# Output tail: next pair's row-block sums moved from GpSimd to the Vector engine, post-norm and residual refused into a pre-scaled form, last row block rescheduled

A Trainium2 kernel in raw Bass, reviewed for correctness before it was run.

## The reference

~~~python
import math
import jax, jax.numpy as jnp
from jax import lax
import numpy as np
D_MODEL = 1024
BATCH = 1
SEQ = 1024
DEPTH = 1
MIX_WIDTH = D_MODEL // 2
HG_KEY_DIM = 128
HG_HEADS = MIX_WIDTH // HG_KEY_DIM
HG_VAL_DIM = MIX_WIDTH // HG_HEADS
HG_KEY_WIDTH = HG_HEADS * HG_KEY_DIM
HG_WIDTH = HG_HEADS * HG_VAL_DIM
HG_CHUNK = 64
DIFF_HEAD_DIM = 64
DIFF_HEADS = MIX_WIDTH // (2 * DIFF_HEAD_DIM)
DIFF_QK_WIDTH = DIFF_HEADS * 2 * DIFF_HEAD_DIM
DIFF_V_WIDTH = DIFF_HEADS * 2 * DIFF_HEAD_DIM
Q_BLOCK = 128
IN_WIDTH = 2 * HG_KEY_WIDTH + 2 * HG_WIDTH + 2 * DIFF_QK_WIDTH + 2 * DIFF_V_WIDTH + 2 * D_MODEL
RMS_EPS = 1e-6
kernel_name = "hybrid_hgrn2_diffattn_gated_block"
def rms_norm(x, gain):
    xf = x.astype(jnp.float32)
    xf = xf * lax.rsqrt(jnp.mean(xf * xf, axis=-1, keepdims=True) + RMS_EPS)
    return (xf * gain.astype(jnp.float32)).astype(x.dtype)
def hgrn2_chunked(q, k, v, log_f):
    B, S, H, DK = q.shape
    DV = v.shape[-1]
    N = S // HG_CHUNK
    def to_chunks(t):
        return t.reshape(B, N, HG_CHUNK, H, t.shape[-1]).transpose(1, 0, 3, 2, 4)
    qc, kc, vc, gc = to_chunks(q), to_chunks(k), to_chunks(v), to_chunks(log_f)
    bc = jnp.cumsum(gc, axis=3)
    causal = jnp.tril(jnp.ones((HG_CHUNK, HG_CHUNK), dtype=bool))[:, :, None]
    def step(state, inp):
        qt, kt, vt, bt = inp
        o_inter = jnp.einsum('bhtd,bhde->bhte', qt * jnp.exp(bt), state)
        rel = bt[:, :, :, None, :] - bt[:, :, None, :, :]
        decay = jnp.exp(jnp.where(causal, rel, -jnp.inf))
        scores = jnp.einsum('bhtd,bhtsd,bhsd->bhts', qt, decay, kt)
        o = o_inter + jnp.einsum('bhts,bhse->bhte', scores, vt)
        b_last = bt[:, :, -1:, :]
        state = (jnp.exp(b_last[:, :, 0, :])[..., None] * state
                 + jnp.einsum('bhsd,bhse->bhde', kt * jnp.exp(b_last - bt), vt))
        return state, o
    state0 = jnp.zeros((B, H, DK, DV), jnp.float32)
    _, o = lax.scan(step, state0, (qc, kc, vc, bc))
    return o.transpose(1, 0, 3, 2, 4).reshape(B, S, H, DV)
def diff_attention(q, k, v, lam):
    B, S, H, _, DH = q.shape
    NB = S // Q_BLOCK
    qb = (q.astype(jnp.float32) * (DH ** -0.5)).reshape(B, NB, Q_BLOCK, H, 2, DH).transpose(1, 0, 3, 4, 2, 5)
    kt = k.astype(jnp.float32).transpose(0, 2, 3, 1, 4)
    vt = v.astype(jnp.float32).transpose(0, 2, 1, 3)
    kpos = jnp.arange(S)
    def one_block(args):
        q_blk, blk = args
        s = jnp.einsum('bhjqd,bhjkd->bhjqk', q_blk, kt)
        qpos = blk * Q_BLOCK + jnp.arange(Q_BLOCK)
        mask = kpos[None, :] <= qpos[:, None]
        p = jax.nn.softmax(jnp.where(mask, s, -jnp.inf), axis=-1)
        a = p[:, :, 0] - lam * p[:, :, 1]
        return jnp.einsum('bhqk,bhke->bhqe', a, vt)
    o = lax.map(one_block, (qb, jnp.arange(NB)))
    return o.transpose(1, 0, 3, 2, 4).reshape(B, S, H, 2 * DH)
def setup_inputs(seed: int = 0) -> dict:
    key = jax.random.key(seed)
    ks = jax.random.split(key, 20)
    f32 = jnp.float32
    n = lambda k, shape, s: jax.random.normal(k, shape, f32) * s
    return {
        "x": n(ks[0], (BATCH, SEQ, D_MODEL), 1.0),
        "c": n(ks[1], (BATCH, D_MODEL), 1.0),
        "w_ada": n(ks[2], (DEPTH, D_MODEL, 3 * D_MODEL), D_MODEL ** -0.5),
        "b_ada": n(ks[3], (DEPTH, 3 * D_MODEL), 0.01),
        "g_pre": 1.0 + n(ks[4], (DEPTH, D_MODEL), 0.02),
        "g_post": 1.0 + n(ks[5], (DEPTH, D_MODEL), 0.02),
        "w_in": n(ks[6], (DEPTH, D_MODEL, IN_WIDTH), D_MODEL ** -0.5),
        "lb_logits": n(ks[7], (DEPTH + 1, HG_KEY_WIDTH), 0.5),
        "hg_norm_gain": 1.0 + n(ks[8], (DEPTH, HG_WIDTH), 0.02),
        "lambda_q1": n(ks[9], (DEPTH, DIFF_HEAD_DIM), 0.1),
        "lambda_k1": n(ks[10], (DEPTH, DIFF_HEAD_DIM), 0.1),
        "lambda_q2": n(ks[11], (DEPTH, DIFF_HEAD_DIM), 0.1),
        "lambda_k2": n(ks[12], (DEPTH, DIFF_HEAD_DIM), 0.1),
        "diff_norm_gain": 1.0 + n(ks[13], (DEPTH, DIFF_V_WIDTH), 0.02),
        "w_branch_a": n(ks[14], (DEPTH, HG_WIDTH, D_MODEL), HG_WIDTH ** -0.5),
        "w_branch_b": n(ks[15], (DEPTH, DIFF_V_WIDTH, D_MODEL), DIFF_V_WIDTH ** -0.5),
        "w_out": n(ks[16], (DEPTH, D_MODEL, D_MODEL), D_MODEL ** -0.5),
    }
def reference(x, c, w_ada, b_ada, g_pre, g_post, w_in, lb_logits, hg_norm_gain,
              lambda_q1, lambda_k1, lambda_q2, lambda_k2, diff_norm_gain,
              w_branch_a, w_branch_b, w_out):
    B, S, _ = x.shape
    f32 = jnp.float32
    split_sizes = [HG_KEY_WIDTH, HG_KEY_WIDTH, HG_WIDTH, HG_WIDTH,
                   DIFF_QK_WIDTH, DIFF_QK_WIDTH, DIFF_V_WIDTH, DIFF_V_WIDTH,
                   D_MODEL, D_MODEL]
    split_idx = [int(v) for v in np.cumsum(split_sizes)[:-1]]
    lb_all = jnp.cumsum(jax.nn.softmax(lb_logits.astype(f32), axis=0), axis=0)
    for l in range(DEPTH):
        mod = jax.nn.silu(c) @ w_ada[l] + b_ada[l]
        shift, scale, gate = jnp.split(mod, 3, axis=-1)
        h = rms_norm(x, g_pre[l]) * (1.0 + scale[:, None, :]) + shift[:, None, :]
        proj = h @ w_in[l]
        hq, hf, hi, hg, dq, dk, dv, dg, ma, mb = jnp.split(proj, split_idx, axis=-1)
        lb = lb_all[l].reshape(HG_HEADS, HG_KEY_DIM)
        log_lb, log_1m_lb = jnp.log(lb), jnp.log1p(-lb)
        fz = hf.reshape(B, S, HG_HEADS, HG_KEY_DIM).astype(f32)
        log_f = jnp.logaddexp(log_lb, log_1m_lb + jax.nn.log_sigmoid(fz))
        k_in = jnp.exp(log_1m_lb + jax.nn.log_sigmoid(-fz))
        o_a = hgrn2_chunked(hq.reshape(B, S, HG_HEADS, HG_KEY_DIM).astype(f32), k_in,
                            hi.reshape(B, S, HG_HEADS, HG_VAL_DIM).astype(f32), log_f)
        o_a = rms_norm(o_a, hg_norm_gain[l].reshape(HG_HEADS, HG_VAL_DIM))
        o_a = o_a.reshape(B, S, HG_WIDTH).astype(x.dtype) * jax.nn.silu(hg)
        lam_init = 0.8 - 0.6 * math.exp(-0.3 * l)
        lam = (jnp.exp(jnp.sum(lambda_q1[l].astype(f32) * lambda_k1[l].astype(f32)))
               - jnp.exp(jnp.sum(lambda_q2[l].astype(f32) * lambda_k2[l].astype(f32))) + lam_init)
        o_b = diff_attention(dq.reshape(B, S, DIFF_HEADS, 2, DIFF_HEAD_DIM),
                             dk.reshape(B, S, DIFF_HEADS, 2, DIFF_HEAD_DIM),
                             dv.reshape(B, S, DIFF_HEADS, 2 * DIFF_HEAD_DIM), lam)
        o_b = rms_norm(o_b, diff_norm_gain[l].reshape(DIFF_HEADS, 2 * DIFF_HEAD_DIM)) * (1.0 - lam_init)
        o_b = o_b.reshape(B, S, DIFF_V_WIDTH).astype(x.dtype) * jax.nn.silu(dg)
        y = jax.nn.sigmoid(ma) * (o_a @ w_branch_a[l]) + jax.nn.sigmoid(mb) * (o_b @ w_branch_b[l])
        y = y @ w_out[l]
        x = x + gate[:, None, :] * rms_norm(y, g_post[l])
    return x
_drawn_inputs = setup_inputs
def setup_inputs(seed=0):
    import zlib
    import numpy as np
    out = dict(_drawn_inputs(seed))
    spreads = {}
    factors = {'b_ada': 3.826,
     'g_pre': 3.243,
     'g_post': 13.595,
     'hg_norm_gain': 31.342,
     'lambda_q1': 27.691,
     'lambda_k1': 41.558,
     'lambda_k2': 37.352,
     'diff_norm_gain': 38.007,
     'lambda_q2': 8.0}
    for name, (base, spread) in spreads.items():
        noise = np.random.default_rng([zlib.crc32(name.encode()), seed]).standard_normal(out[name].shape)
        drawn = base * np.exp(spread * noise) if base else spread * noise
        out[name] = __import__('jax').numpy.asarray(drawn.astype(out[name].dtype))
    for name, factor in factors.items():
        out[name] = (out[name] * factor).astype(out[name].dtype)
    return out
~~~

## The kernel before

This version passed the check below.

Parts that the change does not touch are left out, as marked.

~~~python
from contextlib import ExitStack
import numpy as np
import concourse.bass as bass
from concourse import mybir
ALU = mybir.AluOpType
ACT = mybir.ActivationFunctionType
AX_X = mybir.AxisListType.X
F32 = mybir.dt.float32
F32R = mybir.dt.float32r
I32 = mybir.dt.int32
P = 128
D = 1024
S = 1024
KT = D // P
NT = S // P
HALF = 512
HEADS = 4
MIX = 512
LEVELS = [1, 2, 4, 8, 16, 32, 64]
EPS = 1e-6
LAM_INIT = 0.8 - 0.6 * 1.0
NEG = -1e30
BIG = 2.0 ** 64
DOWN = 2.0 ** -8
UP = 2.0 ** 16
RS = 2.0 ** -12
OVER = P / (RS * 2.0 ** 128)
RS_HALF = 2.0 ** -6
SCRATCH = 1024
BASE = {"q": 0, "f": 512, "i": 1024, "hg": 1536, "dq": 2048, "dk": 2560, "dv": 3072, "dg": 3584,
        "ma": 4096, "mb": 5120}
PAIRS = [("f", "q"), ("i", "hg"), ("dv", "dq"), ("dk", "dg")]
GROUPS = 4 * (HEADS + 2)
PROD = 7
STEPS = GROUPS * PROD
ROUND = 4 * PROD
PAIRS_OUT = NT // 2
END = STEPS + PAIRS_OUT * PROD
M1, M2, M6, M5, M7, M3, M4 = range(PROD)
COPIED = (M1, M6, M5, M4)
ADDED = (M2, M7, M3)
# ... lines 42 to 64 left out
SLOTS = 2 * STEPS
ROUND_SLOTS = 2 * ROUND
ROWS = [7, 6, 5, 4, 3, 2, 1, 0]
QK_AT = [2, 7, 12, 17, 22, 27, 32, 36]
EXP_AT = [4, 9, 14, 19, 24, 29, 34, 37]
COMB_AT = [6, 11, 16, 21, 26, 31, 35, 39]
TR_AT = [(8, 9), (13, 14), (18, 19), (23, 24), (28,), (33,), (37,), (41,)]
PV_AT = [11, 16, 21, 26, 30, 35, 39, 43]
DVT_AT = (0, 3)
SSB_AT = (34, 50)
CLIPB_AT, SQB_AT, OVERB_AT, ROOTB_AT, FINB_AT = (30, 45), (31, 46), (42, 51), (45, 53), (46, 54)
GATEB_AT, MULB_AT = (10, 13), (11, 14)
F_AT = (10, 13)
LEV_AT = [18, 23, 28, 32, 37, 41, 45, 48]
VT_AT, KT_AT, ST_AT, O_AT, SSA_AT = (21, 26), (50, 51), (53, 54), (56, 57), (61, 63)
CLIPA_AT, SQA_AT, OVERA_AT, ROOTA_AT, FINA_AT = (58, 59), (59, 60), (63, 70), (73, 73), (75, 76)
GATEA_AT, MULA_AT = (25, 28), (26, 29)
GATEA_0, MULA_0 = (30, 33), (31, 34)
SUM_HIGH_AT = {16: M6, 20: M5, 24: M7, 28: M4}
SUM_LOW_AT = {17: M6, 21: M5, 26: M7, 30: M4}
EVICT_AT = {19: (2, 0), 23: (2, 1), 27: (3, 0), 29: (3, 1)}
PIECES = [(0, 2), (2, 4), (4, 8)]
# ... lines 87 to 110 left out
ORDER = [u for m in range(SLOTS) for u in units(m)]
AT = {u: n for n, u in enumerate(ORDER)}
BANK_Y = {"ssa": "act", "pv": "act", "kt": "act", "o": "act", "lev": "dve", "st": "dve"}
BANK_X = {"tr": "act", "vt": "act", "dvt": "act", "ssb": "act"}
# ... lines 115 to 124 left out
Y_ALL_ACT = sum(BANK_Y.get(u[0]) == "act" for u in ORDER)
Y_ALL_DVE = sum(BANK_Y.get(u[0]) == "dve" for u in ORDER)
X_ALL = sum(u[0] in BANK_X for u in ORDER)
# ... lines 128 to 130 left out
def build(nc, x, c, w_ada, b_ada, g_pre, g_post, w_in, lb_logits, hg_norm_gain, lambda_q1, lambda_k1,
          lambda_q2, lambda_k2, diff_norm_gain, w_branch_a, w_branch_b, w_out, out):
    ctx = ExitStack()
    with ctx:
        BLOCK = 4096
        START = SCRATCH + 128
# ... lines 137 to 141 left out
        ADA_AT = [[8 + kk / 2 for kk in range(KT)], [12 + kk / 2 for kk in range(KT)],
# ... lines 143 to 180 left out
        Y_AT = [36, 38, 40, 41, 43, 37, 39, 42]
        y = [block_at(f"y{m}", Y_AT[m]) for m in range(KT)]
        y_all = block_at("y_all", 44, 8)
        sb = [y_all[:, m * S:(m + 1) * S] for m in range(KT)]
        o_raw = [[block_at(f"o_raw{b}{h}", (0, 12)[b] + h) for h in range(HEADS)] for b in range(2)]
        o_hi = [block_at(f"o_hi{b}", (4, 16)[b], 4, F32R) for b in range(2)]
        o_lo = [block_at(f"o_lo{b}", (8, 20)[b], 4, F32R) for b in range(2)]
        wb_raw = [block_at(f"wb_raw{z}", 28 + z / 2, 0.5) for z in range(2)]
        wb_hi = [block_at(f"wb_hi{z}", 29 + z / 2, 0.5, F32R) for z in range(2)]
        wb_lo = [block_at(f"wb_lo{z}", 52 + z / 2, 0.5, F32R) for z in range(2)]
        wo_12 = block_at("wo_12", 24, 2)
        wo_22 = block_at("wo_22", 30, 2)
        y_sum = block_at("y_sum", 29, 0.5)
        gp_row = block_at("gp_row", 53)
        sq_o = block_at("sq_o", 28)
        rows_o = [[block_at(f"rows_o{z}{j}", 36 + 2 * z + j) for j in range(2)] for z in range(2)]
        res = [block_at(f"res{n}", 40 + n) for n in range(4)]
        small_at = [START + 54 * BLOCK + 2048]
        def small(name, n, dt=F32):
            t = nc.alloc_sbuf_tensor_at(name, [P, n], dt, offset=small_at[0])
            small_at[0] += 4 * ((n + 7) // 8 * 8)
            return t
        ident = small("ident", P)
        causal = small("causal", P)
        ones = small("ones", P)
        cols = small("cols", 256)
        masks = [small(f"mask{n}", 64) for n in range(len(LEVELS) - 1)]
        used = [0]
        def col(n):
            used[0] += n
            return cols[:, used[0] - n:used[0]]
        c_col, b_mod, b_gate = col(KT), col(2 * KT), col(KT)
        pre_col, post_col = col(KT), col(KT)
        gain_a, gain_b, lb_raw = col(HEADS), col(HEADS), col(2 * HEADS)
        VECS = used[0]
        vec_cols = cols[:, 0:VECS]
        c_sig, c_silu, gate_col = col(KT), col(KT), col(KT)
        mod_b, mod_1, mod_s = col(KT), col(KT), col(KT)
        mod_both = cols[:, used[0] - 3 * KT:used[0] - KT].rearrange("p (z e) -> p z e", z=2)
        b_both = b_mod.rearrange("p (z e) -> p z e", z=2)
        lb_diff, lb, one_less_lb = col(HEADS), col(HEADS), col(HEADS)
        ss_x, r_x = col(NT), col(NT)
        f64_, f128_ = col(16), col(8)
        lam_sum, lam_exp, neg_lam = col(2), col(2), col(1)
        mx, nm, den, rden, c1 = col(2), col(4), col(4), col(2), col(1)
        ss_o, r_o, t_o = col(NT), col(NT), col(1)
        assert used[0] <= 256
        o_dram = [nc.dram_tensor(f"o_kept{b}", [HEADS, P, S], F32).ap() for b in "ab"]
        pj = [ctx.enter_context(nc.psum_tensor(f"pj{n}", [P, HALF], F32)) for n in range(2)]
        sp = ctx.enter_context(nc.psum_tensor("sp", [P, 2, 1024], F32))
        bx = ctx.enter_context(nc.psum_tensor("bx", [P, HALF], F32))
        by = ctx.enter_context(nc.psum_tensor("by", [P, HALF], F32))
        def sem(name):
            return ctx.enter_context(nc.semaphore(name))
        s_small = sem("s_small")
        s_vect = sem("s_vect")
        s_vec = sem("s_vec")
        s_lam = sem("s_lam")
# ... lines 239 to 297 left out
        s_bro = sem("s_bro")
        s_ysum = sem("s_ysum")
        s_wo = [sem(f"s_wo{n}") for n in range(4)]
        s_agl = [sem(f"s_agl{n}") for n in range(4)]
        s_agd = sem("s_agd")
        s_gpr = sem("s_gpr")
        s_gps = sem("s_gps")
        s_gp = sem("s_gp")
        s_gb = sem("s_gb")
        s_y2s = sem("s_y2s")
        s_ro = sem("s_ro")
        s_rsqo = sem("s_rsqo")
        s_y2f = sem("s_y2f")
        s_xr = [sem(f"s_xr{n}") for n in range(4)]
        s_fin, s_finp = sem("s_fin"), sem("s_finp")
        s_out = [sem(f"s_out{n}") for n in range(2)]
        w_in_v = w_in[0].rearrange("(k p) n -> p k n", p=P)
        x_v = x[0]
        out_v = out[0]
        nc_ok = nc.allow_non_contiguous_dma(reason="columns of small vectors")
        ctx.enter_context(nc_ok)
        block = ctx.enter_context(nc.Block())
        mod_bank = sp[:, 1, HALF:2 * HALF]
        br_banks = [by, bx, sp[:, 1, 0:HALF], sp[:, 1, HALF:2 * HALF]]
        first_banks = [[by[:, :], bx[:, :]], [pj[0][:, :], pj[1][:, :]],
                       [sp[:, 0, 0:HALF], sp[:, 0, HALF:2 * HALF]], [sp[:, 1, 0:HALF], mod_bank]]
        XT_BANKS = [0, 1, 2, 3, 4, 5, 6, 0, 4, 5, 6, 4, 5, 6, 4, 5]
# ... lines 325 to 327 left out
        def home(g, j, half):
# ... lines 329 to 331 left out
            return part(buf, half)
        def y_tile(j, kh, t):
            v = y_all[:, :].rearrange("p (k n) -> p k n", k=KT)
            return v[:, 4 * kh:4 * kh + 4, (t + 4 * j) * P:(t + 4 * j + 1) * P]
        def in_four(t):
            return t.rearrange("p (k n) -> p k n", k=4)
        def y_free(eng, e):
# ... lines 339 to 346 left out
        def _(sp_):
            def load_w(g):
                for m in range(4):
# ... lines 350 to 352 left out
                    sp_.dma_start(w_raw[g % 2][m][:, :].rearrange("p (k n) -> p k n", k=4),
                                  w_in_v[:, 4 * kh:4 * kh + 4, base:base + P]).then_inc(s_wq[g % 2][m], 16)
            def load_wb(m):
                b, mm = divmod(m, KT)
# ... lines 357 to 359 left out
                sp_.dma_start(wb_raw[m % 2][:, :].rearrange("p (k n) -> p k n", k=HEADS),
                              src[:, :, mm * P:(mm + 1) * P]).then_inc(s_wb[m % 2], 16)
            def load_half(g, kh):
                for j in range(2):
                    name, n = tile_of(g, j)
                    base = BASE[name] + P * n
                    sp_.dma_start(w_raw[g][2 * j + kh][:, :].rearrange("p (k n) -> p k n", k=4),
                                  w_in_v[:, 4 * kh:4 * kh + 4, base:base + P]).then_inc(s_wq[g][2 * j + kh], 16)
            w_mod = w_ada[0, :, 0:2 * D].rearrange("k (z f) -> k z f", z=2)
            for half in range(2):
# ... lines 370 to 382 left out
            for g in range(2, GROUPS):
                sp_.wait_ge(s_wlo, 6 if g == 2 else use(PROD * (g - 1)))
                load_w(g)
                if g == 3:
# ... lines 387 to 401 left out
            for b in range(2):
                sp_.wait_ge(s_kept[b], 16 * HEADS)
            sp_.wait_ge(s_wlo, use(PROD * (GROUPS - 1)))
            load_wb(0)
            load_wb(1)
            sp_.wait_ge(s_proj, use(STEPS - PROD + M1) + 1)
            for h in range(HEADS):
                sp_.dma_start(o_raw[0][h][:, :], o_dram[0][h]).then_inc(s_or[0], 16)
            sp_.wait_ge(s_proj, use(STEPS - PROD + M5) + 1)
            for h in range(HEADS):
                sp_.dma_start(o_raw[1][h][:, :], o_dram[1][h]).then_inc(s_or[1], 16)
            def load_wo(n, dst, kh, nh):
                src = w_out[0, kh * HALF:(kh + 1) * HALF, nh * HALF:(nh + 1) * HALF].rearrange("(k p) n -> p k n", p=P)
                sp_.dma_start(in_four(dst[:, :]), src).then_inc(s_wo[n], 16)
            def load_res(i):
                t, j = divmod(i, 2)
                sp_.dma_start(res[i % 4][:, :], x_v[(t + 4 * j) * P:(t + 4 * j + 1) * P, :]).then_inc(s_xr[i % 4], 16)
            sp_.wait_ge(s_olo[0], HEADS)
            load_wo(0, b_raw[M1], 0, 0)
            for m in range(2, 2 * KT):
                load_wb(m)
                if m == 2:
                    sp_.wait_ge(s_proj, use(STEPS - 1) + 1)
                    load_wo(1, wo_12, 0, 1)
                if m == 3:
                    sp_.wait_ge(s_wlo, use(STEPS - 1) + 1)
                    load_wo(2, wo_22, 1, 1)
                if m == 10:
                    sp_.wait_ge(s_unit["br"], 16)
                    load_wo(3, b_raw[M2], 1, 0)
            sp_.wait_ge(s_ysum, 2 * KT)
            for i in range(4):
                load_res(i)
            for i in range(NT - 1):
                t, j = divmod(i, 2)
                sp_.wait_ge(s_fin, i + 1)
                sp_.dma_start(out_v[(t + 4 * j) * P:(t + 4 * j + 1) * P, :], rows_o[t % 2][j][:, :]).then_inc(s_out[t % 2], 16)
                if i + 4 < NT:
                    load_res(i + 4)
            last = rows_o[1][1]
            sp_.wait_ge(s_fin, NT)
            sp_.dma_start(out_v[(NT - 1) * P:NT * P, HALF:D], part(last, 1)).then_inc(s_out[1], 16)
            sp_.wait_ge(s_finp, 1)
            sp_.dma_start(out_v[(NT - 1) * P:NT * P, 0:HALF], part(last, 0)).then_inc(s_out[1], 16)
            sp_.wait_ge(s_out[0], 16 * NT // 2)
            sp_.wait_ge(s_out[1], 16 * NT // 2 + 16)
        N_IDENT = 10 + 1
        N_CONST = 10 + 2 + 6 + 6
        @block.gpsimd
        def _(pool):
            def select(view, pattern, base, mult, fill, op=ALU.is_ge):
                pool.affine_select(out=view, in_=view, compare_op=op, fill=fill, base=base,
                                   pattern=pattern, channel_multiplier=mult).then_inc(s_const, 1)
                done[0] += 1
            done = [0]
# ... lines 457 to 467 left out
            sums = [0]
            def combine(dst, a, b, op):
                if sums[0]:
                    pool.wait_ge(s_wsum, sums[0])
                pool.tensor_tensor(dst[:, :], a[:, :], b[:, :], op).then_inc(s_wsum, 1)
                sums[0] += 1
                pool.wait_ge(s_wsum, sums[0])
            def ring_free(v):
                if v >= 4:
# ... lines 477 to 479 left out
            def low(v, g, raw):
# ... lines 481 to 484 left out
                pool.tensor_tensor(w_lo[slot(v)][:, :], raw[:, :], w_hi[slot(v)][:, :].bitcast(F32),
                                   ALU.subtract).then_inc(s_wlo, 1)
            def split(v, g, raw):
                if not high_on_act(g):
# ... lines 489 to 494 left out
            def weights(g, m):
# ... lines 496 to 505 left out
                elif m == M6:
                    s2 = w_sum[slot(v)]
                    pool.wait_ge(s_wq[g % 2][3], 16 * (g // 2 + 1))
                    pool.wait_ge(s_wlo, v)
                    combine(a12, a12, a22, ALU.subtract)
                    ring_free(v)
# ... lines 512 to 521 left out
            for v in range(8):
                kh, j = divmod(v, 4)
                ring_free(v)
                pool.wait_ge(s_wq[j // 2][2 * (j % 2) + kh], 16)
                split(v, 0, w_raw[j // 2][2 * (j % 2) + kh])
            first_sum(2)
# ... lines 528 to 532 left out
            def wb_low(m):
# ... lines 534 to 537 left out
                pool.tensor_tensor(wb_lo[z][:, :], wb_raw[z][:, :], wb_hi[z][:, :].bitcast(F32),
                                   ALU.subtract).then_inc(s_wblo, 1)
            for m in range(2 * KT):
                wb_low(m)
            def combine_y(dst, a, b, op):
                pool.wait_ge(s_wsum, sums[0])
                pool.tensor_tensor(dst, a, b, op).then_inc(s_wsum, 1)
                sums[0] += 1
                pool.wait_ge(s_wsum, sums[0])
            def low_y(v, raw):
                ring_free(v)
                pool.wait_ge(s_whj, act_highs(v) + 1)
                pool.tensor_tensor(in_four(w_lo[slot(v)][:, :]), raw, in_four(w_hi[slot(v)][:, :].bitcast(F32)),
                                   ALU.subtract).then_inc(s_wlo, 1)
            def first_sum_y(t):
                pool.wait_ge(s_ysum, KT)
                combine_y(y_tile(1, 0, t), y_tile(0, 0, t), y_tile(1, 0, t), ALU.subtract)
            s2 = in_four(y_sum[:, :])
            def second_sum_y(t):
                pool.wait_ge(s_ysum, 2 * KT)
                pool.wait_ge(s_unit["br"], 4 * KT)
                combine_y(s2, y_tile(1, 1, t), y_tile(1, 0, t), ALU.subtract)
            first_sum_y(0)
            for t in range(PAIRS_OUT):
                a11, a12, a21, a22 = [y_tile(j, kh, t) for j in range(2) for kh in range(2)]
                v = use(STEPS + PROD * t)
                low_y(v + M1, a11)
                low_y(v + M2, a12)
                if t == 0:
                    second_sum_y(0)
                pool.wait_ge(s_wlo, v + M6)
                combine_y(a11, s2, a11, ALU.add)
                low_y(v + M6, s2)
                combine_y(a12, a12, a22, ALU.subtract)
                low_y(v + M5, a11)
                low_y(v + M7, a21)
                combine_y(a12, a12, a21, ALU.add)
                low_y(v + M3, a12)
                low_y(v + M4, a22)
                if t + 1 < PAIRS_OUT:
                    first_sum_y(t + 1)
                    second_sum_y(t + 1)
            pool.wait_ge(s_y2f, NT)
            pool.wait_ge(s_xr[3], 32)
            last = rows_o[1][1]
            pool.tensor_tensor(part(last, 0), part(last, 0), part(res[3], 0), ALU.add).then_inc(s_finp, 1)
        @block.tensor
        def _(pe):
            def unit(u):
                name, h, n = u
                if name in BANK_X:
                    if x_act(u):
                        pe.wait_ge(s_xa, x_act(u))
                elif name in BANK_Y:
                    if y_act(u):
                        pe.wait_ge(s_ya, y_act(u))
                    if y_dve(u):
                        pe.wait_ge(s_yd, y_dve(u))
                if name == "qk":
                    i = n
                    pe.wait_ge(s_pja, act_reads(at_product(h, 2, M4)))
                    pe.wait_ge(s_pjd, dve_reads(at_product(h, 3, M3)))
                    w = (i + 1) * P
                    if row_no(h, i) > 0:
# ... lines 602 to 623 left out
                elif name in ("vt", "dvt"):
                    if name == "vt" and h == 0:
                        pe.wait_ge(s_pja, 5 + n)
                    else:
                        pe.wait_ge(s_pjd, dve_reads(at_product(h, 1 if name == "vt" else 2, M3 if n else M2)))
                    for kk in range(4):
                        cc = 4 * n + kk
                        last = pe.transpose(bx[:, kk * P:(kk + 1) * P], stage[:, cc * P:(cc + 1) * P], ident[:, :])
                elif name == "lev":
                    if n == 0:
                        pe.wait_ge(s_f, 2 * h + 2)
                        pe.wait_ge(s_pja, act_reads(at_product(h, 0, M4)))
                        if h:
                            pe.wait_ge(s_pjd, dve_reads(at_product(h, 0, M7)))
                    else:
                        pe.wait_ge(s_upd, 8 * h + n)
# ... lines 640 to 831 left out
        def _(act):
# ... lines 833 to 854 left out
            HI_OF = ((M1, M7), (M2, M3))
# ... lines 856 to 1021 left out
            def unit(u):
# ... lines 1023 to 1051 left out
                elif name == "ssa":
                    act.wait_ge(s_unit["ssa"], 2 * h + n + 1)
                    act.activation(part(rms, n), by[:, :], ACT.Copy, scale=UP * RS / P, bias=EPS * RS).then_inc(s_ya, 1)
                elif name == "ssb":
                    act.wait_ge(s_unit["ssb"], 2 * h + n + 1)
                    if n:
                        act.wait_ge(s_obh, 2 * h + 1)
                    act.activation(sig[:, :], bx[:, :], ACT.Copy, scale=UP * RS / P, bias=EPS * RS).then_inc(s_xa, 1)
            def o_high(b):
                act.wait_ge(s_or[b], 16 * HEADS)
                act.wait_ge(s_proj, use(STEPS - PROD + (M2 if b == 0 else M7)) + 1)
                for h in range(HEADS):
                    act.activation(o_hi[b][:, h * S:(h + 1) * S], o_raw[b][h][:, :], ACT.Copy).then_inc(s_ohi[b], 1)
# ... lines 1065 to 1074 left out
            for m in range(2 * PROD, SLOTS + 2):
# ... lines 1076 to 1088 left out
                for h, e in recurrence(m, GATEA_AT, GATEA_0):
                    if h == 0:
                        act.wait_ge(s_pja, 8)
                        gate_sig(gate_a, 1 - e)
                    elif e == 0:
                        act.wait_ge(s_pjd, dve_reads(at_product(h, 1, M7)))
                        gate_sig(gate_a, 1)
                    else:
                        act.wait_ge(s_pja, act_reads(at_product(h, 1, M4)))
                        gate_sig(gate_a, 0)
                for h, e in attention(m, GATEB_AT):
                    if h and e == 0:
                        act.wait_ge(s_obh, 2 * h)
                    if e == 0:
                        act.wait_ge(s_pjd, dve_reads(at_product(h, 3, M7)))
                        gate_sig(gate_b, 1)
                    else:
                        act.wait_ge(s_pja, act_reads(at_product(h, 3, M4)))
                        gate_sig(gate_b, 0)
                for h, e in recurrence(m, F_AT):
# ... lines 1109 to 1143 left out
                if m == 2 * (STEPS - PROD + M7 + 2):
                    o_high(1)
                if m in (SLOTS - 10, SLOTS - 8):
                    wb_high((m - SLOTS + 10) // 2)
            def y_high(n):
                g, m = divmod(n, PROD)
                t = g - GROUPS
                v = use(n)
                a11, a12, a21, a22 = [y_tile(j, kh, t) for j in range(2) for kh in range(2)]
                act.wait_ge(s_proj, ring_at(v))
                if m in (M1, M2, M4):
                    act.wait_ge(s_ysum, {M1: KT - 1, M2: 2 * KT - 1, M4: 2 * KT}[m])
                else:
                    act.wait_ge(s_wsum, 5 * (g - 2) + {M6: 2, M5: 3, M7: 1, M3: 5}[m])
                raw = {M1: a11, M2: a12, M6: in_four(y_sum[:, :]), M5: a11, M7: a21, M3: a12, M4: a22}[m]
                act.activation(in_four(w_hi[slot(v)][:, :]), raw, ACT.Copy).then_inc(s_whj, 1)
            for n in range(4 * KT):
                if n % 2 == 0 and 2 <= n < 4 * KT - 2:
                    wb_high(n // 2 + 1)
                if n == 6:
                    act.wait_ge(s_olo[0], HEADS)
                    act.wait_ge(s_wo[0], 16)
                    sum_high(M1, b_raw[M1])
                if n == 10:
                    act.wait_ge(s_olo[1], HEADS)
                    act.wait_ge(s_t1, 5)
                    sum_high(M5, b_raw[M5])
                if n == 18:
                    act.wait_ge(s_t2, 5)
                    act.wait_ge(s_unit["br"], 16)
                    sum_high(M6, b_raw[M4])
                    act.wait_ge(s_gb, 1)
                    act.activation(gp_row[:, 0:HALF], pj[0][:, :], ACT.Copy)
                    act.activation(gp_row[:, HALF:D], pj[1][:, :], ACT.Copy).then_inc(s_gpr, 1)
                if n == 20:
                    act.wait_ge(s_wo[3], 16)
                    sum_high(M2, b_raw[M2])
                if n == 24:
                    act.activation(t_o, ones[:, 0:1], ACT.Sqrt)
                if n == 28:
                    y_high(STEPS + M1)
            def square_o(i, src, dst):
                if i:
                    act.wait_ge(s_y2s, i)
                act.activation(sq_o[:, 0:src.shape[-1]], src, ACT.Square, accum_out=dst).then_inc(s_y2s, 1)
            def root_o(i):
                act.wait_ge(s_ro, i + 1)
                act.activation(r_o[:, i:i + 1], r_o[:, i:i + 1], ACT.Sqrt, scale=RS_HALF * RS_HALF).then_inc(s_rsqo, 1)
            y_high(STEPS + M2)
            act.wait_ge(s_unit["br"], 4 * KT)
            sum_high(M3, wo_22)
            for n in range(STEPS, END):
                t, x = divmod(n - STEPS, PROD)
                if n > STEPS:
                    event(n - 1)
                if n + 2 < END:
                    y_high(n + 2)
                if t == 0 and x == 1:
                    act.wait_ge(s_t3, 2)
                    sum_high(M7, b_raw[M7])
                if t == 0 and x == 2:
                    sum_high(M4, b_raw[M4])
                if t and x == 0:
                    i = 2 * t - 1
                    act.wait_ge(s_pja, act_reads(n - 1))
                    square_o(i, rows_o[(t - 1) % 2][1][:, :], ss_o[:, i:i + 1])
                if t and x == 1:
                    root_o(2 * t - 1)
                if x == PROD - 1:
                    i = 2 * t
                    act.wait_ge(s_pjd, dve_reads(n - 1))
                    square_o(i, rows_o[t % 2][0][:, :], ss_o[:, i:i + 1])
                    root_o(i)
            square_o(NT - 1, part(rows_o[1][1], 1), ss_o[:, NT - 1:NT])
            act.wait_ge(s_proj, use(END - 1) + 1)
            square_o(NT, pj[(END - 1) % 2][:, :], t_o)
            root_o(NT - 1)
        @block.vector
        def _(dve):
            seq = [0]
            def then(ins):
                seq[0] += 1
                ins.then_inc(s_dv, 1)
                dve.wait_ge(s_dv, seq[0])
            dve.wait_ge(s_vect, 1)
            dve.tensor_copy(vec_cols, mod_bank[:, 0:VECS]).then_inc(s_vec, 1)
            dve.wait_ge(s_vec, 1)
            dve.tensor_tensor(lb_diff, lb_raw[:, 0:HEADS], lb_raw[:, HEADS:2 * HEADS], ALU.subtract).then_inc(s_lb, 1)
            dve.wait_ge(s_sigc, 1)
            then(dve.tensor_tensor(c_silu, c_col, c_sig, ALU.mult))
            dve.tensor_scalar(gain_a, gain_a, RS_HALF, None, ALU.mult)
            dve.tensor_scalar(gain_b, gain_b, (1.0 - LAM_INIT) * RS_HALF, None, ALU.mult).then_inc(s_gain, 1)
            def norm(half):
                dve.wait_ge(s_ssx, 4 * half + 4)
                ts = slice(4 * half, 4 * half + 4)
                then(dve.tensor_scalar(ss_x[:, ts], ss_x[:, ts], RS / D, EPS * RS, ALU.mult, ALU.add))
                dve.reciprocal(r_x[:, ts], ss_x[:, ts]).then_inc(s_rx, 1)
            def scale_x(t):
                x_t = x_in[:, t * D:(t + 1) * D]
                dve.tensor_scalar(x_t, x_t, r_x[:, t:t + 1], None, ALU.mult).then_inc(s_xna, 1)
            def add_ada(p, kk):
# ... lines 1245 to 1250 left out
                else:
                    dve.wait_ge(s_acc, KT * p + kk)
                    dve.scalar_tensor_tensor(out=part_acc, in0=ada[p][kk][:, :], scalar=c_silu[:, kk:kk + 1], in1=part_acc,
                                             op0=ALU.mult, op1=ALU.add).then_inc(s_acc, 1)
            def mod_piece(p):
                a, b = PIECES[p]
# ... lines 1257 to 1261 left out
            LO_OF = ((M1, M7), (M2, M3))
            def block_low(e):
# ... lines 1264 to 1266 left out
                dve.tensor_tensor(part(b_lo[m], kk), part(xq[kh][th], kk), part(b_hi[m], kk).bitcast(F32),
                                  ALU.subtract).then_inc(s_bl, 1)
            norm(0)
            dve.wait_ge(s_rsq, 1)
# ... lines 1271 to 1301 left out
            for kk in range(4):
                dve.tensor_tensor(part(b_raw[M5], kk), part(xq[0][1], kk), part(xq[0][0], kk), ALU.subtract).then_inc(s_t1, 1)
                block_low(8 + kk)
            dve.wait_ge(s_t1, 4)
            for kk in range(4):
                block_low(12 + kk)
            for kk in range(4):
                dve.tensor_tensor(part(b_raw[M6], kk), part(xq[1][1], kk), part(b_raw[M5], kk), ALU.subtract).then_inc(s_t2, 1)
            dve.wait_ge(s_t2, 4)
            dve.tensor_tensor(b_raw[M4][:, :], xq[1][0][:, :], b_raw[M6][:, :], ALU.subtract).then_inc(s_t4, 1)
            dve.wait_ge(s_proj, 4)
            dve.tensor_tensor(b_raw[M7][:, :], xq[1][1][:, :], xq[0][1][:, :], ALU.subtract).then_inc(s_t3, 1)
            def sum_low(m, raw):
                dve.wait_ge(s_bhi[m], 1)
                dve.tensor_tensor(b_lo[m][:, :], raw[:, :], b_hi[m][:, :].bitcast(F32), ALU.subtract).then_inc(s_blo[m], 1)
            dve.wait_ge(s_gain, 1)
            dve.wait_ge(s_sigc, 3)
            dve.wait_ge(s_const, N_CONST)
            def event(n):
# ... lines 1321 to 1326 left out
                if g >= GROUPS:
                    t = g - GROUPS
                    dve.wait_ge(s_ysum, 2 * KT)
                    if t >= 2:
                        dve.wait_ge(s_out[t % 2], 32 * (t // 2))
                    dve.wait_ge(s_proj, use(n) + 1)
                    dve.wait_ge(s_pja, act_reads({M2: n - 1, M7: n - 1, M3: n - 3}[m]))
                    dve.tensor_tensor(part(rows_o[t % 2][j], half), pj[n % 2][:, :], snap[:, :], ALU.add).then_inc(s_pjd, 1)
                    return
# ... lines 1336 to 1462 left out
            def o_low(b):
                for h in range(HEADS):
                    dve.wait_ge(s_ohi[b], h + 1)
                    if h == 0:
                        dve.wait_ge(s_proj, use(STEPS - PROD + (M6 if b == 0 else M3)) + 1)
                    cut = slice(h * S, (h + 1) * S)
                    dve.tensor_tensor(o_lo[b][:, cut], o_raw[b][h][:, :], o_hi[b][:, cut].bitcast(F32),
                                      ALU.subtract).then_inc(s_olo[b], 1)
            for m in range(2 * PROD, SLOTS + 2):
                n, z = divmod(m, 2)
# ... lines 1473 to 1500 left out
                if m in range(30, 54, 3):
# ... lines 1502 to 1505 left out
                    else:
                        dve.wait_ge(s_agd, kk)
                        dve.scalar_tensor_tensor(out=acc_g[:, :], in0=ada_g[kk % 4][:, :], scalar=c_silu[:, kk:kk + 1],
                                                 in1=acc_g[:, :], op0=ALU.mult, op1=ALU.add).then_inc(s_agd, 1)
                if m in SUM_LOW_AT:
                    sum_low(SUM_LOW_AT[m], b_raw[SUM_LOW_AT[m]])
# ... lines 1512 to 1528 left out
            def combine_w(m, a, b, done):
                dve.tensor_tensor(b_raw[m][:, :], a[:, :], b[:, :], ALU.subtract).then_inc(done, 1)
            def low_w(m, raw, done):
                dve.wait_ge(s_bhi[m], done)
                dve.tensor_tensor(b_lo[m][:, :], raw[:, :], b_hi[m][:, :].bitcast(F32), ALU.subtract).then_inc(s_blo[m], 1)
            for n in range(4 * KT):
                b, mh = divmod(n, 2 * KT)
# ... lines 1536 to 1538 left out
                elif n == 2 * KT:
                    dve.wait_ge(s_ms, 28)
                    dve.wait_ge(s_pja, act_reads(STEPS - 1))
                dve.wait_ge(s_unit["br"], n + 1)
                bank = br_banks[n % 4]
                if b == 0:
                    dve.tensor_tensor(part(y[m], half), bank[:, :], part(y[m], half), ALU.mult).then_inc(s_bro, 1)
                else:
                    dve.tensor_tensor(part(sb[m], half), bank[:, :], part(sb[m], half), ALU.mult).then_inc(s_bro, 1)
                    dve.wait_ge(s_bro, n + 1)
                    dve.tensor_tensor(part(sb[m], half), part(y[m], half), part(sb[m], half), ALU.add).then_inc(s_ysum, 1)
                if n == 6:
                    dve.wait_ge(s_olo[1], HEADS)
# ... lines 1552 to 1554 left out
                if n == 8:
                    dve.wait_ge(s_t1, 5)
                    dve.wait_ge(s_wo[2], 16)
                    dve.wait_ge(s_proj, use(STEPS - 1) + 1)
                    combine_w(M4, wo_22, b_raw[M5], s_t2)
                if n == 10:
                    dve.wait_ge(s_t2, 5)
                    low_w(M1, b_raw[M1], 1)
                if n == 12:
                    low_w(M5, b_raw[M5], 2)
                if n == 18:
                    low_w(M6, b_raw[M4], 2)
                if n == 20:
                    dve.wait_ge(s_wo[3], 16)
                    dve.wait_ge(s_blo[M6], 2)
                    combine_w(M4, b_raw[M2], b_raw[M4], s_t4)
                if n == 22:
                    dve.wait_ge(s_t4, 2)
                    low_w(M2, b_raw[M2], 1)
            def norm_o(i):
                t, j = divmod(i, 2)
                if i == NT - 1:
                    dve.wait_ge(s_y2s, NT + 1)
                    then(dve.tensor_tensor(ss_o[:, i:i + 1], ss_o[:, i:i + 1], t_o, ALU.add))
                else:
                    dve.wait_ge(s_y2s, i + 1)
                then(dve.tensor_scalar(ss_o[:, i:i + 1], ss_o[:, i:i + 1], RS / D, EPS * RS, ALU.mult, ALU.add))
                dve.reciprocal(r_o[:, i:i + 1], ss_o[:, i:i + 1]).then_inc(s_ro, 1)
                dve.wait_ge(s_rsqo, i + 1)
                if i == 0:
                    dve.wait_ge(s_gpr, 1)
            def finish_o(i):
                t, j = divmod(i, 2)
                o = rows_o[t % 2][j][:, :]
                norm_o(i)
                dve.scalar_tensor_tensor(out=o, in0=o, scalar=r_o[:, i:i + 1], in1=gp_row[:, :],
                                         op0=ALU.mult, op1=ALU.mult).then_inc(s_y2f, 1)
                dve.wait_ge(s_y2f, i + 1)
                dve.wait_ge(s_xr[i % 4], 16 * (i // 4 + 1))
                dve.tensor_tensor(o, o, res[i % 4][:, :], ALU.add).then_inc(s_fin, 1)
            dve.wait_ge(s_unit["br"], 4 * KT)
            combine_w(M7, wo_22, wo_12, s_t3)
            low_w(M3, wo_22, 1)
            for n in range(STEPS + 1, END):
                t, x = divmod(n - STEPS, PROD)
                event(n - 1)
                if t == 0 and x == 2:
                    dve.wait_ge(s_t3, 2)
                    low_w(M7, b_raw[M7], 2)
                    low_w(M4, b_raw[M4], 2)
                if t and x == 1:
                    finish_o(2 * t - 1)
                if x == PROD - 1:
                    finish_o(2 * t)
            norm_o(NT - 1)
            last = rows_o[1][1]
            for n, src in enumerate((pj[(END - 1) % 2][:, :], part(last, 1))):
                dve.scalar_tensor_tensor(out=part(last, n), in0=src, scalar=r_o[:, NT - 1:NT], in1=part(gp_row, n),
                                         op0=ALU.mult, op1=ALU.mult).then_inc(s_y2f, 1)
            dve.wait_ge(s_y2f, NT + 1)
            dve.wait_ge(s_xr[3], 32)
            dve.tensor_tensor(part(last, 1), part(last, 1), part(res[3], 1), ALU.add).then_inc(s_fin, 1)
_INS = ["x", "c", "w_ada", "b_ada", "g_pre", "g_post", "w_in", "lb_logits", "hg_norm_gain", "lambda_q1", "lambda_k1",
        "lambda_q2", "lambda_k2", "diff_norm_gain", "w_branch_a", "w_branch_b", "w_out"]
def kernel(**inputs):
    import concourse.bacc as bacc
    from concourse.bass_utils import run_bass_kernel_spmd
    nc = bacc.Bacc("TRN2", target_bir_lowering=False, num_devices=1, dynamic_dma_scratch_size=SCRATCH)
    arrays, args = {}, []
    for name in _INS:
        a = np.ascontiguousarray(inputs[name])
        arrays[f"in_{name}"] = a
        args.append(nc.dram_tensor(f"in_{name}", a.shape, mybir.dt.from_np(a.dtype), kind="ExternalInput").ap())
    out = nc.dram_tensor("out_x", inputs["x"].shape, F32, kind="ExternalOutput").ap()
# ... lines 1629 to 1632 left out
~~~

## The change

The output product's per-pair sums `a11 - a21` and `a22 - a21` for pairs 1 to 3 move from GpSimd to the Vector engine, so GpSimd only forms low parts and three sums per pair. The post-norm multiplies each row block by `gp_row` early into a `scaled` buffer, so that once the root is known a single `scalar_tensor_tensor` applies it and adds the residual. For the last row block, the half that is ready first is squared and scaled ahead of the final product. Only a short chain then remains after the last matmul, and GpSimd's final add disappears.

~~~diff
--- before.py
+++ after.py
@@ -192,8 +192,9 @@
         wo_22 = block_at("wo_22", 30, 2)
         y_sum = block_at("y_sum", 29, 0.5)
         gp_row = block_at("gp_row", 53)
         sq_o = block_at("sq_o", 28)
+        scaled = [block_at(f"scaled{j}", (52, 30)[j]) for j in range(2)]
         rows_o = [[block_at(f"rows_o{z}{j}", 36 + 2 * z + j) for j in range(2)] for z in range(2)]
         res = [block_at(f"res{n}", 40 + n) for n in range(4)]
         small_at = [START + 54 * BLOCK + 2048]
         def small(name, n, dt=F32):
@@ -222,9 +223,9 @@
         ss_x, r_x = col(NT), col(NT)
         f64_, f128_ = col(16), col(8)
         lam_sum, lam_exp, neg_lam = col(2), col(2), col(1)
         mx, nm, den, rden, c1 = col(2), col(4), col(4), col(2), col(1)
-        ss_o, r_o, t_o = col(NT), col(NT), col(1)
+        ss_o, r_o, t_o, part_o = col(NT), col(NT), col(1), col(1)
         assert used[0] <= 256
         o_dram = [nc.dram_tensor(f"o_kept{b}", [HEADS, P, S], F32).ap() for b in "ab"]
         pj = [ctx.enter_context(nc.psum_tensor(f"pj{n}", [P, HALF], F32)) for n in range(2)]
         sp = ctx.enter_context(nc.psum_tensor("sp", [P, 2, 1024], F32))
@@ -306,11 +307,12 @@
         s_gb = sem("s_gb")
         s_y2s = sem("s_y2s")
         s_ro = sem("s_ro")
         s_rsqo = sem("s_rsqo")
-        s_y2f = sem("s_y2f")
         s_xr = [sem(f"s_xr{n}") for n in range(4)]
-        s_fin, s_finp = sem("s_fin"), sem("s_finp")
+        s_fin = sem("s_fin")
+        s_gps_o = sem("s_gps_o")
+        s_dsum = sem("s_dsum")
         s_out = [sem(f"s_out{n}") for n in range(2)]
         w_in_v = w_in[0].rearrange("(k p) n -> p k n", p=P)
         x_v = x[0]
         out_v = out[0]
@@ -440,9 +442,9 @@
                     load_res(i + 4)
             last = rows_o[1][1]
             sp_.wait_ge(s_fin, NT)
             sp_.dma_start(out_v[(NT - 1) * P:NT * P, HALF:D], part(last, 1)).then_inc(s_out[1], 16)
-            sp_.wait_ge(s_finp, 1)
+            sp_.wait_ge(s_fin, NT + 1)
             sp_.dma_start(out_v[(NT - 1) * P:NT * P, 0:HALF], part(last, 0)).then_inc(s_out[1], 16)
             sp_.wait_ge(s_out[0], 16 * NT // 2)
             sp_.wait_ge(s_out[1], 16 * NT // 2 + 16)
         N_IDENT = 10 + 1
@@ -564,8 +566,10 @@
                 low_y(v + M1, a11)
                 low_y(v + M2, a12)
                 if t == 0:
                     second_sum_y(0)
+                else:
+                    pool.wait_ge(s_dsum, 2 * t)
                 pool.wait_ge(s_wlo, v + M6)
                 combine_y(a11, s2, a11, ALU.add)
                 low_y(v + M6, s2)
                 combine_y(a12, a12, a22, ALU.subtract)
@@ -573,15 +577,8 @@
                 low_y(v + M7, a21)
                 combine_y(a12, a12, a21, ALU.add)
                 low_y(v + M3, a12)
                 low_y(v + M4, a22)
-                if t + 1 < PAIRS_OUT:
-                    first_sum_y(t + 1)
-                    second_sum_y(t + 1)
-            pool.wait_ge(s_y2f, NT)
-            pool.wait_ge(s_xr[3], 32)
-            last = rows_o[1][1]
-            pool.tensor_tensor(part(last, 0), part(last, 0), part(res[3], 0), ALU.add).then_inc(s_finp, 1)
         @block.tensor
         def _(pe):
             def unit(u):
                 name, h, n = u
@@ -1152,10 +1149,14 @@
                 a11, a12, a21, a22 = [y_tile(j, kh, t) for j in range(2) for kh in range(2)]
                 act.wait_ge(s_proj, ring_at(v))
                 if m in (M1, M2, M4):
                     act.wait_ge(s_ysum, {M1: KT - 1, M2: 2 * KT - 1, M4: 2 * KT}[m])
+                elif t == 0:
+                    act.wait_ge(s_wsum, 5 * (GROUPS - 2) + {M6: 2, M5: 3, M7: 1, M3: 5}[m])
+                elif m in (M6, M7):
+                    act.wait_ge(s_dsum, 2 * t if m == M6 else 2 * t - 1)
                 else:
-                    act.wait_ge(s_wsum, 5 * (g - 2) + {M6: 2, M5: 3, M7: 1, M3: 5}[m])
+                    act.wait_ge(s_wsum, 5 * (GROUPS - 1) + 3 * (t - 1) + (1 if m == M5 else 3))
                 raw = {M1: a11, M2: a12, M6: in_four(y_sum[:, :]), M5: a11, M7: a21, M3: a12, M4: a22}[m]
                 act.activation(in_four(w_hi[slot(v)][:, :]), raw, ACT.Copy).then_inc(s_whj, 1)
             for n in range(4 * KT):
                 if n % 2 == 0 and 2 <= n < 4 * KT - 2:
@@ -1181,11 +1182,11 @@
                 if n == 24:
                     act.activation(t_o, ones[:, 0:1], ACT.Sqrt)
                 if n == 28:
                     y_high(STEPS + M1)
-            def square_o(i, src, dst):
-                if i:
-                    act.wait_ge(s_y2s, i)
+            def square_o(k, src, dst):
+                if k:
+                    act.wait_ge(s_y2s, k)
                 act.activation(sq_o[:, 0:src.shape[-1]], src, ACT.Square, accum_out=dst).then_inc(s_y2s, 1)
             def root_o(i):
                 act.wait_ge(s_ro, i + 1)
                 act.activation(r_o[:, i:i + 1], r_o[:, i:i + 1], ACT.Sqrt, scale=RS_HALF * RS_HALF).then_inc(s_rsqo, 1)
@@ -1206,16 +1207,18 @@
                 if t and x == 0:
                     i = 2 * t - 1
                     act.wait_ge(s_pja, act_reads(n - 1))
                     square_o(i, rows_o[(t - 1) % 2][1][:, :], ss_o[:, i:i + 1])
-                if t and x == 1:
+                if t and x == 2:
                     root_o(2 * t - 1)
+                if t == PAIRS_OUT - 1 and x == PROD - 2:
+                    act.wait_ge(s_pjd, dve_reads(n - 1))
+                    square_o(NT - 2, part(rows_o[1][1], 1), ss_o[:, NT - 1:NT])
                 if x == PROD - 1:
                     i = 2 * t
                     act.wait_ge(s_pjd, dve_reads(n - 1))
-                    square_o(i, rows_o[t % 2][0][:, :], ss_o[:, i:i + 1])
+                    square_o(i if i < NT - 2 else NT - 1, rows_o[t % 2][0][:, :], ss_o[:, i:i + 1])
                     root_o(i)
-            square_o(NT - 1, part(rows_o[1][1], 1), ss_o[:, NT - 1:NT])
             act.wait_ge(s_proj, use(END - 1) + 1)
             square_o(NT, pj[(END - 1) % 2][:, :], t_o)
             root_o(NT - 1)
         @block.vector
@@ -1571,50 +1574,71 @@
                 if n == 22:
                     dve.wait_ge(s_t4, 2)
                     low_w(M2, b_raw[M2], 1)
             def norm_o(i):
-                t, j = divmod(i, 2)
-                if i == NT - 1:
-                    dve.wait_ge(s_y2s, NT + 1)
-                    then(dve.tensor_tensor(ss_o[:, i:i + 1], ss_o[:, i:i + 1], t_o, ALU.add))
-                else:
-                    dve.wait_ge(s_y2s, i + 1)
+                dve.wait_ge(s_y2s, i + 1 if i < NT - 2 else NT)
                 then(dve.tensor_scalar(ss_o[:, i:i + 1], ss_o[:, i:i + 1], RS / D, EPS * RS, ALU.mult, ALU.add))
                 dve.reciprocal(r_o[:, i:i + 1], ss_o[:, i:i + 1]).then_inc(s_ro, 1)
-                dve.wait_ge(s_rsqo, i + 1)
+            def scale_o(i):
+                t, j = divmod(i, 2)
                 if i == 0:
                     dve.wait_ge(s_gpr, 1)
+                dve.tensor_tensor(scaled[j][:, :], rows_o[t % 2][j][:, :], gp_row[:, :], ALU.mult).then_inc(s_gps_o, 1)
             def finish_o(i):
                 t, j = divmod(i, 2)
-                o = rows_o[t % 2][j][:, :]
-                norm_o(i)
-                dve.scalar_tensor_tensor(out=o, in0=o, scalar=r_o[:, i:i + 1], in1=gp_row[:, :],
-                                         op0=ALU.mult, op1=ALU.mult).then_inc(s_y2f, 1)
-                dve.wait_ge(s_y2f, i + 1)
+                dve.wait_ge(s_rsqo, i + 1)
+                dve.wait_ge(s_gps_o, i + 1 if i < NT - 2 else NT)
                 dve.wait_ge(s_xr[i % 4], 16 * (i // 4 + 1))
-                dve.tensor_tensor(o, o, res[i % 4][:, :], ALU.add).then_inc(s_fin, 1)
+                dve.scalar_tensor_tensor(out=rows_o[t % 2][j][:, :], in0=scaled[j][:, :], scalar=r_o[:, i:i + 1],
+                                         in1=res[i % 4][:, :], op0=ALU.mult, op1=ALU.add).then_inc(s_fin, 1)
+            def sums_y(t):
+                a11, a12, a21, a22 = [y_tile(j, kh, t) for j in range(2) for kh in range(2)]
+                dve.tensor_tensor(a21, a11, a21, ALU.subtract).then_inc(s_dsum, 1)
+                dve.wait_ge(s_dsum, 2 * t - 1)
+                dve.wait_ge(s_wlo, use(STEPS + PROD * (t - 1) + M6) + 1)
+                dve.tensor_tensor(in_four(y_sum[:, :]), a22, a21, ALU.subtract).then_inc(s_dsum, 1)
             dve.wait_ge(s_unit["br"], 4 * KT)
             combine_w(M7, wo_22, wo_12, s_t3)
             low_w(M3, wo_22, 1)
+            last = rows_o[1][1]
             for n in range(STEPS + 1, END):
                 t, x = divmod(n - STEPS, PROD)
                 event(n - 1)
                 if t == 0 and x == 2:
                     dve.wait_ge(s_t3, 2)
                     low_w(M7, b_raw[M7], 2)
                     low_w(M4, b_raw[M4], 2)
                 if t and x == 1:
+                    dve.wait_ge(s_pja, act_reads(STEPS + PROD * (t - 1) + M4))
+                    scale_o(2 * t - 1)
+                if t and x == 2:
+                    norm_o(2 * t - 1)
                     finish_o(2 * t - 1)
+                if x == 4 and t + 1 < PAIRS_OUT:
+                    sums_y(t + 1)
+                if t == PAIRS_OUT - 1 and x == PROD - 2:
+                    dve.wait_ge(s_pjd, dve_reads(n - 1))
+                    dve.tensor_tensor(part(scaled[1], 1), part(last, 1), part(gp_row, 1), ALU.mult).then_inc(s_gps_o, 1)
                 if x == PROD - 1:
-                    finish_o(2 * t)
-            norm_o(NT - 1)
-            last = rows_o[1][1]
-            for n, src in enumerate((pj[(END - 1) % 2][:, :], part(last, 1))):
-                dve.scalar_tensor_tensor(out=part(last, n), in0=src, scalar=r_o[:, NT - 1:NT], in1=part(gp_row, n),
-                                         op0=ALU.mult, op1=ALU.mult).then_inc(s_y2f, 1)
-            dve.wait_ge(s_y2f, NT + 1)
+                    dve.wait_ge(s_pjd, dve_reads(n - 1))
+                    scale_o(2 * t)
+                    if t == PAIRS_OUT - 1:
+                        dve.wait_ge(s_y2s, NT - 1)
+                        then(dve.tensor_scalar(part_o, ss_o[:, NT - 1:NT], RS / D, EPS * RS, ALU.mult, ALU.add))
+                    norm_o(2 * t)
+                    if t < PAIRS_OUT - 1:
+                        finish_o(2 * t)
+            finish_o(NT - 2)
+            dve.wait_ge(s_y2s, NT + 1)
+            then(dve.scalar_tensor_tensor(out=ss_o[:, NT - 1:NT], in0=t_o, scalar=RS / D, in1=part_o, op0=ALU.mult, op1=ALU.add))
+            dve.reciprocal(r_o[:, NT - 1:NT], ss_o[:, NT - 1:NT]).then_inc(s_ro, 1)
+            dve.tensor_tensor(part(scaled[1], 0), pj[(END - 1) % 2][:, :], part(gp_row, 0), ALU.mult).then_inc(s_gps_o, 1)
+            dve.wait_ge(s_rsqo, NT)
+            dve.wait_ge(s_gps_o, NT + 1)
             dve.wait_ge(s_xr[3], 32)
-            dve.tensor_tensor(part(last, 1), part(last, 1), part(res[3], 1), ALU.add).then_inc(s_fin, 1)
+            for half in (1, 0):
+                dve.scalar_tensor_tensor(out=part(last, half), in0=part(scaled[1], half), scalar=r_o[:, NT - 1:NT],
+                                         in1=part(res[3], half), op0=ALU.mult, op1=ALU.add).then_inc(s_fin, 1)
 _INS = ["x", "c", "w_ada", "b_ada", "g_pre", "g_post", "w_in", "lb_logits", "hg_norm_gain", "lambda_q1", "lambda_k1",
         "lambda_q2", "lambda_k2", "diff_norm_gain", "w_branch_a", "w_branch_b", "w_out"]
 def kernel(**inputs):
     import concourse.bacc as bacc
~~~

## The check

The check is the build for the chip, then a run in the instruction-level simulator with its race detector on. The run must end, and the outputs must be finite and agree with the reference within bounds. The ways it can end:

A. it passes
B. a data race: two accesses to the same memory (SBUF, PSUM or DRAM) that nothing orders, a PSUM bank conflict among them
C. a semaphore race: a wait that different increments can meet, or an increment or clear that is not ordered with a wait and can change what the wait sees
D. deadlock or hang: instructions wait on each other for ever, whether the build finds the cycle, the simulator stops, or the run times out
E. NaN or inf turns up in an output or on the way
F. wrong values: finite, but they differ from the reference by more than the check allows
G. a read of memory that was never written or still holds another tile's data, or an access out of bounds
H. the build refuses the kernel: no space, an operand or instruction that the hardware rules do not allow, or a check of the builder such as low-precision accumulation
I. the chip stops the program with an error

## The review, before the run

**New buffers.**
- `scaled[0]` takes block 52, which is `wb_lo`. Its first write follows `dve.wait_ge(s_unit["br"], 4 * KT)`, so PE has finished with it.
- `scaled[1]` takes block 30, the first half of `wo_22`. ACT's read in `sum_high(M3, wo_22)` precedes `low_w(M3, wo_22, 1)` through `s_bhi`. DVE's own reads are several waits before pair 1.
- Reuse of `scaled[j]` is ordered. The earlier write is waited through `s_gps_o`. The earlier `finish_o` read is followed by a DVE self-wait (`s_dsum`, `then` or `s_pjd`) before the next write.
- `part_o` brings the columns to 200 of 256.

**`s_dsum`.**
- `sums_y(t)` runs in pair t-1 at x == 4 and adds two, so the count is 2t-1 and then 2t. Its self-wait of `2 * t - 1` is right.
- GpSimd waits `2 * t` before overwriting `a11` or reading `y_sum`.
- ACT waits 2t for M6 and 2t-1 for M7.

**`y_sum` reuse.** The last readers of pair t-1 are GpSimd's `combine_y(a11, s2, a11)`, ACT's M6 high and GpSimd's M6 low. The low follows the other two. DVE waits `s_wlo >= use(STEPS + PROD * (t - 1) + M6) + 1`, which is exactly that low. The `s_ysum` wait in the M2 event covers the y data.

**`s_wsum`.** Pair 0 still makes five sums from 5·(GROUPS-2), ending at 5·(GROUPS-1). Later pairs make three: `a11` at +1, `a12` at +2 and +3. The formula gives M5 → 1 and M3 → 3 plus 3(t-1), which matches.

**`s_y2s`.** Squares k = 0..5 fill `ss_o[0..5]`. k = 6 fills `ss_o[7]` from the M7 half, k = 7 fills `ss_o[6]`, and k = 8 fills `t_o`. DVE waits i+1 for i < 6, then 7 for `part_o`, 8 for `norm_o(6)` and 9 for the tail. All agree.

**`s_gps_o`.** `scale_o(0..5)` gives 1..6, the early half 7, `scale_o(6)` 8 and the last half 9. `finish_o` waits i+1, `finish_o(6)` waits 8, and the tail waits 9.

**`s_ro`, `s_rsqo`, `s_fin`.** `s_ro` and `s_rsqo` both reach 8. `s_fin` reaches 7 after `finish_o(6)`, 8 after half 1 and 9 after half 0, matching the two SP waits.

**Row buffers.**
- `scale_o(2t-1)` waits for ACT's M4 of pair t-1. DVE's M7 half was covered by the `s_pjd` wait at x == 6.
- `finish_o` overwrites rows only after `s_rsqo` (ACT's square done) and `s_gps_o` (its own read done).
- In the tail, `part(last, 0)` still holds pair 1's output, but the pair 3 events waited `s_out[1] >= 32`.

**PSUM.** ACT squares `pj[1]`. DVE reads the same bank only after `s_y2s >= NT + 1`, so the reads do not meet, and PE's write is ordered through ACT's `s_proj` wait.

**Deadlock.**
- ACT's `root_o(2t-1)` now sits at x == 2, behind its M7 high. It needs DVE's `norm_o` at x == 2, which follows M2's event. M2 needs only ACT work from x <= 1.
- DVE at x == 4 needs the M6 low, which needs ACT's x == 0 work.
- ACT's M6 high of pair t needs DVE's x == 4 of pair t-1.
- At x == 5 of pair 3, ACT waits on the M7 event, which needs ACT only up to x == 4.
- No cycle found.

**Numerics.** `(row * gp) * r + res` reorders multiplications at safe magnitudes. `t_o * RS/D + (ss * RS/D + EPS * RS)` equals the old expression.

**Least trusted.** The block 52 and 30 aliases deserve the least trust, since part of the address map is not shown and `snap` must lie elsewhere. The live ranges of `wb_lo` and `wo_22` in the passing version support them. Disjoint strided `y_all` tiles touched by two engines without an order already occurred there: ACT's M1 high beside GpSimd's `first_sum_y(t + 1)`. A hidden use of the removed `s_y2f` would break the build, but none is visible.

Chances: A 87%, B 5%, C 1%, D 2%, E 0.5%, F 2%, G 0.5%, H 1.5%, I 0.5%.

Forecast: A

## The result

The version passed the check. It also gave the right result on a Trainium2 chip.

## An earlier try

An earlier version of this change failed with a data race:

~~~text
PsumBankConflict: PSUM bank conflict (core 0): Activation READ(pj1) and the earlier DVE READ(pj1) both use PSUM bank 1, partitions 0-31, and nothing orders them: the earlier instruction is DVE instruction #702 and engine Activation is only synchronized with DVE instructions through #701. Two engines may not access one 2048-byte PSUM bank within the same 32-partition quadrant at the same time, reads included and whether or not their bytes overlap (here partitions 0-127 on DVE and 0-127 on Activation): the bank is one single-ported RAM per partition and the hardware does not arbitrate. On trn2 the NEFF runs to completion and NRT reports TRAINIUM_NC_ERROR_TYPE_PSUM_COLLISION (NRT_EXEC_COMPLETED_WITH_ERR, code 1004), a colliding read can return corrupted data and a colliding Activation or DVE write is mostly dropped; measured for every pairing of a PE write, an Activation read or write and a DVE read or write in one block, clean across quadrants and across banks. Order the two with a semaphore wait, or put them on different banks. (neuron-cc's scheduler fences such pairs, in a pass concourse does not run; Tile serializes the accesses to each PSUM bank.)
[cut]
~~~

From that version to this one:

~~~diff
--- before.py
+++ after.py
@@ -1621,24 +1621,23 @@
                 if x == PROD - 1:
                     dve.wait_ge(s_pjd, dve_reads(n - 1))
                     scale_o(2 * t)
                     if t == PAIRS_OUT - 1:
                         dve.wait_ge(s_y2s, NT - 1)
                         then(dve.tensor_scalar(part_o, ss_o[:, NT - 1:NT], RS / D, EPS * RS, ALU.mult, ALU.add))
                     norm_o(2 * t)
                     if t < PAIRS_OUT - 1:
                         finish_o(2 * t)
-            dve.wait_ge(s_proj, use(END - 1) + 1)
-            dve.tensor_tensor(part(scaled[1], 0), pj[(END - 1) % 2][:, :], part(gp_row, 0), ALU.mult).then_inc(s_gps_o, 1)
+            finish_o(NT - 2)
             dve.wait_ge(s_y2s, NT + 1)
             then(dve.scalar_tensor_tensor(out=ss_o[:, NT - 1:NT], in0=t_o, scalar=RS / D, in1=part_o, op0=ALU.mult, op1=ALU.add))
             dve.reciprocal(r_o[:, NT - 1:NT], ss_o[:, NT - 1:NT]).then_inc(s_ro, 1)
-            finish_o(NT - 2)
+            dve.tensor_tensor(part(scaled[1], 0), pj[(END - 1) % 2][:, :], part(gp_row, 0), ALU.mult).then_inc(s_gps_o, 1)
             dve.wait_ge(s_rsqo, NT)
             dve.wait_ge(s_gps_o, NT + 1)
             dve.wait_ge(s_xr[3], 32)
             for half in (1, 0):
                 dve.scalar_tensor_tensor(out=part(last, half), in0=part(scaled[1], half), scalar=r_o[:, NT - 1:NT],
                                          in1=part(res[3], half), op0=ALU.mult, op1=ALU.add).then_inc(s_fin, 1)
 _INS = ["x", "c", "w_ada", "b_ada", "g_pre", "g_post", "w_in", "lb_logits", "hg_norm_gain", "lambda_q1", "lambda_k1",
         "lambda_q2", "lambda_k2", "diff_norm_gain", "w_branch_a", "w_branch_b", "w_out"]
 def kernel(**inputs):
~~~

## Which parts matter

Each of these was run through the same check:

- the change without its part at lines 1156 to 1187 (from `else:`) of the kernel before: deadlocked ("DeadlockException: Deadlock detected! / simulate(): machine quiescent with 11 timeline(s) still parked — deadlock: /   core 0 I-10088: parked on SemWait { wait: SyncWait { sync_type: semaphore, id: 172, ant_name: Some("s_pja"), wait_mode: sem_ge_imm, wait_value: Some(101), wait_reg: None }, receive_overhead_ns: 7 }")

## Why

**The last PSUM bank.** STEPS is 168 and END is 196, so `pj[(END - 1) % 2]` is `pj[1]`. Two engines read it at the end. ACT runs `square_o(NT, pj[(END - 1) % 2][:, :], t_o)`, and DVE multiplies the same bank by `part(gp_row, 0)`.

In the earlier try DVE waited only `dve.wait_ge(s_proj, use(END - 1) + 1)`, the same wait as ACT. Both were ordered after PE and neither was ordered against the other. The tool stopped on this: "Activation READ(pj1) and the earlier DVE READ(pj1)".

In the version that passed, DVE's read comes after `dve.wait_ge(s_y2s, NT + 1)`. Nine squares raise `s_y2s`, and the ninth is ACT's read of `pj[1]`, so 9 means that read has finished. DVE is also after PE, because ACT's square itself waited on `s_proj`. Moving DVE's multiply above the `s_y2s` wait would leave the two reads unordered again, as in the earlier try.

**The `s_wsum` count.** Pair 0 still makes five GpSimd sums, from 110 to 115. Pairs 1 to 3 now make three each. ACT's waits follow with `5 * (GROUPS - 1) + 3 * (t - 1)`, while M6 and M7 wait on `s_dsum`.

The run without lines 1156 to 1187 kept the old formula and deadlocked. For pair 1 and M6 that formula gives 5·(25-2)+2 = 117.
- In GpSimd's code, `combine_y(a11, s2, a11, ALU.add)` comes first and brings the count to 116. Next is `low_y(v + M6, s2)`, which waits on `s_whj`. Only after it comes `combine_y(a12, a12, a22, ALU.subtract)`, which would give 117.
- In ACT's `y_high`, the `s_wsum` wait stands before the activation that raises `s_whj` for M6.

So ACT waits for the 117th sum, and GpSimd waits for ACT's M6 high before it reaches that sum. The printed message shows one parked wait, on `s_pja` for 101. That this lies downstream of the cycle is a deduction from the code.

**`y_sum` and the moved sums.** DVE rewrites `y_sum` only after `s_wlo` passes pair t-1's M6 low. That low follows GpSimd's own `combine_y` and ACT's M6 high. GpSimd's `pool.wait_ge(s_dsum, 2 * t)` keeps it from overwriting `a11` before DVE has read it. As far as the printed code shows, dropping either wait would leave an unordered write against a read (not run).

**Order of the squares.** The early half of the last block is the seventh square and row block 6 is the eighth. Hence `norm_o` waits `i + 1 if i < NT - 2 else NT`. A plain `i + 1` would give 7 for block 6, met by the wrong square, and `ss_o[6]` could be read unwritten (not run). The `s_gps_o` wait in `finish_o` carries the same exception for the same reason.

**The stores.** `s_fin` reaches 7 after `finish_o(NT - 2)`, then 8 for half 1 and 9 for half 0. SP waits `NT` before sending half 1 and `NT + 1` before half 0. Reversing `(1, 0)` would send a half not yet finished (not run).

**Not settled.** The two extra runs bear only on the order of the last steps on the Vector engine, with the bank reads among them, and on ACT's `s_wsum` and `s_dsum` waits in `y_high`. The blocks reused by `scaled` rest on the code and the pass. Helpers such as `act_highs`, `use` and `sum_high` are left out above.

## On a chip

This version already gave the right result on a Trainium2 chip, but how many runs that covers is not shown. The Trainium skill, page "PSUM — Partial Sum Buffer", says colliding reads on one bank and quadrant can return wrong data near the edge of the overlap even without an error. The safety of the last `pj[1]` reads therefore rests on the `s_y2s` wait in the code more than on any single good run.

## The review in hindsight

The review was right. The step that decided it was "DVE reads the same bank only after `s_y2s >= NT + 1`, so the reads do not meet, and PE's write is ordered through ACT's `s_proj` wait." It treated two reads of one bank as a conflict and found the increment that separates them. That is exactly the place where the earlier try failed.

The second deciding step was the count in the `s_wsum` paragraph: pair 0 ending at 5·(GROUPS-1), then three per pair, with M5 at +1 and M3 at +3. The run with the old waits restored deadlocked.

There is no real flaw in the forecast. The paragraph on least trust named the `scaled` aliases, while the two extra runs failed at the bank order and at the sum counts. The review closed both with numbers all the same. Its deadlock list covers the new `s_dsum` and `root_o` chains. It does not set GpSimd's `low_y(v + M6, s2)` against an `s_wsum` wait for M6, which is where the old waits made a cycle; in the version reviewed M6 waits on `s_dsum` after pair 0.

## What to carry to other kernels

When a tail is reordered so that two engines consume the last matmul's bank, give one of them a wait on the other's completion; a shared wait on the producer does not order the two against each other, and reads against reads in one bank and quadrant count as a collision. When work moves from one engine to another, recompute every wait on the old engine's counter for each later trip. A target set too high deadlocks where the counting engine itself waits on the waiter before it makes the next increment.
